# A change to a kernel

A Trainium2 kernel in Tile. Each change is traced through the code before it is run; then its result is given, and at the end why.

## The inputs

From the reference program:

~~~python
D_MODEL = 1024
BATCH = 1
SEQ = 1024
DEPTH = 2
DEC_BATCH = 8
DEC_SEQ = 8
PAST_LEN = 8192
PAGE_SIZE = 128
N_MIXERS = 2
N_A = (DEPTH + 1) // 2
N_B = DEPTH // 2
CONV_A = 3
CONV_B = 31
D_FF = ((8 * D_MODEL // 3 + 255) // 256) * 256
PLE_DIM = 256
RMS_EPS = 1e-6
LN_EPS = 1e-5
kernel_name = "hybrid_shortconv_conformer_decoder_step"
_first_inputs = setup_inputs
_narrow_inputs = setup_inputs
_drawn_inputs = setup_inputs
def setup_inputs(seed: int = 0) -> dict:
    key = jax.random.key(seed)
    ks = iter(jax.random.split(key, 40))
    f32 = jnp.float32
    D = D_MODEL
    def nrm(shape, scale):
        return jax.random.normal(next(ks), shape, f32) * scale
    def gain(shape):
        return 1.0 + nrm(shape, 0.01)
    return {
        "x_prompt": nrm((BATCH, SEQ, D), 1.0),
        "x_sample": nrm((DEC_BATCH, DEC_SEQ, D), 1.0),
        "p_prompt": nrm((DEPTH, BATCH, SEQ, PLE_DIM), 1.0),
        "p_sample": nrm((DEPTH, DEC_BATCH, DEC_SEQ, PLE_DIM), 1.0),
        "state_conv_a": nrm((N_A, DEC_BATCH, CONV_A - 1, D), 1.0),
        "state_conv_b": nrm((N_B, DEC_BATCH, CONV_B - 1, D), 0.5),
        "g_mix": gain((DEPTH, D)),
        "g_ffn": gain((DEPTH, D)),
        "g_ple": gain((DEPTH, D)),
        "g_final": gain((D,)),
        "a_w_in": nrm((N_A, D, 3 * D), D ** -0.5),
        "a_conv": nrm((N_A, CONV_A, D), CONV_A ** -0.5),
        "a_w_out": nrm((N_A, D, D), D ** -0.5),
        "b_w_pw1": nrm((N_B, D, 2 * D), D ** -0.5),
        "b_b_pw1": nrm((N_B, 2 * D), 0.01),
        "b_conv": nrm((N_B, CONV_B, D), CONV_B ** -0.5),
        "b_b_conv": nrm((N_B, D), 0.01),
        "b_ln_g": gain((N_B, D)),
        "b_ln_b": nrm((N_B, D), 0.01),
        "b_w_pw2": nrm((N_B, D, D), D ** -0.5),
        "b_b_pw2": nrm((N_B, D), 0.01),
        "ffn_w_gu": nrm((DEPTH, D, 2 * D_FF), D ** -0.5),
        "ffn_w_down": nrm((DEPTH, D_FF, D), D_FF ** -0.5),
        "ple_w_gate": nrm((DEPTH, D, D), D ** -0.5),
        "ple_w_proj": nrm((DEPTH, PLE_DIM, D), PLE_DIM ** -0.5),
    }
def setup_inputs(seed=0):
    import zlib
    import numpy as np
    out = dict(_first_inputs(seed))
    spreads = {}
    factors = {}
    for name, (base, spread) in spreads.items():
        noise = np.random.default_rng([zlib.crc32(name.encode()), seed]).standard_normal(out[name].shape)
        drawn = base * np.exp(spread * noise) if base else spread * noise
        out[name] = __import__('jax').numpy.asarray(drawn.astype(out[name].dtype))
    for name, factor in factors.items():
        out[name] = (out[name] * factor).astype(out[name].dtype)
    return out
def setup_inputs(seed=0):
    out = dict(_narrow_inputs(seed))
    wider = {'g_mix': 3.67,
     'g_ffn': 8.83,
     'g_ple': 12.0,
     'g_final': 6.4,
     'b_b_pw1': 5.84,
     'b_b_conv': 8.81,
     'b_ln_g': 12.0,
     'b_ln_b': 12.0,
     'b_b_pw2': 11.21}
    for name, times in wider.items():
        mean = out[name].mean()
        out[name] = (mean + times * (out[name] - mean)).astype(out[name].dtype)
    return out
def setup_inputs(seed=0):
    import zlib
    import numpy as np
    out = dict(_drawn_inputs(seed))
    spreads = {}
    factors = {'g_ple': 2.738}
    for name, (base, spread) in spreads.items():
        noise = np.random.default_rng([zlib.crc32(name.encode()), seed]).standard_normal(out[name].shape)
        drawn = base * np.exp(spread * noise) if base else spread * noise
        out[name] = __import__('jax').numpy.asarray(drawn.astype(out[name].dtype))
    for name, factor in factors.items():
        out[name] = (out[name] * factor).astype(out[name].dtype)
    return out
~~~

## The kernel

This version passes the check below. Parts that the changes do not touch are left out, as marked.

~~~python
from collections import deque
from contextlib import ExitStack
import numpy as np
import concourse.bacc as bacc
import concourse.bass as bass
import concourse.tile as tile
from concourse import mybir
from concourse._compat import with_exitstack
from concourse._compat import with_exitstack
from concourse._compat import with_exitstack
from concourse.bass_utils import run_bass_kernel_spmd
F32 = mybir.dt.float32
# ... lines 13 to 15 left out
PSUM = bass.MemoryType.PSUM
P = 128
D = 1024
KD = D // P
DFF = 2816
KF = DFF // P
PLE = 256
KP = PLE // P
SEQ = 1024
NS = 8
LS = 8
T = SEQ + NS * LS
CA = 3
CB = 31
HALF = 512
# ... lines 31 to 36 stand in the diff
    ("g_mix", 2 * KD), ("g_ffn", 2 * KD), ("g_ple", 2 * KD), ("g_final", KD),
    ("a_conv", CA * KD), ("b_b_pw1", 2 * KD), ("b_conv", CB * KD), ("b_b_conv", KD),
    ("b_ln_g", KD), ("b_ln_b", KD), ("b_b_pw2", KD),
):
    _V[_name] = _nv
    _nv += _n
NV = _nv
LA = CA - 1
LB = CB - 1
UA0_COLS = LA + SEQ + NS * (LA + LS)
SMP_A = LA + SEQ
UA_COLS = LB + HALF
UB_COLS = LB + HALF + NS * (LB + LS)
# ... lines 50 to 59 stand in the diff
GJ = Group(0, T, [(0, 288), (288, 512), (800, 288)], 224, 1536)
GA = Group(0, HALF, [(0, HALF)], 0, 512)
GB = Group(HALF, TB, [(0, TB // 2), (TB // 2, TB // 2)], HALF - TB // 2, 1024)
def hidden_order(split):
    starts = np.cumsum([0] + split).tolist()
    ops = [("up", i) for i in range(split[0])]
    for b, n in enumerate(split):
        nxt = range(starts[b + 1], starts[b + 2]) if b + 1 < len(split) else range(0)
        if len(nxt):
            ops.append(("up", nxt[0]))
        ops.append(("down", b, starts[b], n))
        ops += [("up", i) for i in nxt[1:]]
    return ops
def ple_order():
    ops = [("gate", 0), ("gate", 1), ("proj", 0)]
    for j in range(2, KD):
        ops += [("gate", j), ("proj", j - 1)]
    return ops + [("proj", KD - 1)]
def smp(a):
    return a.rearrange("p (s c) -> p s c", s=NS)
class Net:
    RAW, RING = 2, 3
    def __init__(self, ctx, tc, xT, wall, pT, sa, sb, vecs, yT, sa_p, sa_s, sb_p, sb_s):
        self.ctx, self.tc, self.nc = ctx, tc, tc.nc
# ... lines 84 to 95 stand in the diff
            t = self.pw.tile([P, KD * P], F32, name="wraw", tag="wraw", bufs=self.RAW)
            self.nc.sync.dma_start(t, self.wall[self.order[self.n_raw]])
            self.raw[self.n_raw] = t
            self.n_raw += 1
    def prep_to(self, n):
        nc = self.nc
        while self.n_prep < min(n, len(self.order)):
            u = self.n_prep
            self.fetch_to(u + 1)
            raw = self.raw.pop(u)
            hi = self.pw.tile([P, KD * P], F32R, name="whi", tag="whi", bufs=self.RING)
            lo = self.pw.tile([P, KD * P], F32R, name="wlo", tag="wlo", bufs=self.RING)
            nc.scalar.activation(hi, raw, AF.Copy)
            nc.gpsimd.tensor_tensor(lo, raw, hi.bitcast(F32), ALU.subtract)
            self.hi[u], self.lo[u] = hi, lo
            self.n_prep += 1
# ... lines 112 to 152 stand in the diff
    def split(self, dst, src, scale=None):
        nc = self.nc
        nc.scalar.activation(dst[:, 0], src, AF.Copy, scale=1.0 if scale is None else scale)
        if scale is None:
            nc.vector.tensor_tensor(dst[:, 1], src, dst[:, 0].bitcast(F32), ALU.subtract)
        else:
            nc.vector.scalar_tensor_tensor(
                dst[:, 1], src, scale, dst[:, 0].bitcast(F32), ALU.mult, ALU.subtract)
    def tmp(self, g, name="t"):
        return self.pt.tile([P, self.TW], F32, name=name, tag="t")[:, :g.n]
# ... lines 163 to 169 stand in the diff
        nc = self.nc
        acc = self.sqacc[:, g.off:g.off + g.n]
        if j == 0:
            nc.scalar.activation(acc, self.hs(g, j), AF.Square)
        else:
            sq = self.tmp(g, "sq")
            nc.scalar.activation(sq, self.hs(g, j), AF.Square)
            nc.gpsimd.tensor_tensor(acc, acc, sq, ALU.add)
    def ones_mm(self, ps, src):
        self.nc.tensor.matmul(ps, self.ones, src, start=True, stop=True)
    def rsqrt(self, v, out, g):
        nc = self.nc
        e = self.tmp(g, "nt")
        nc.scalar.activation(out, v, AF.Abs_reciprocal_sqrt)
        nc.vector.tensor_tensor(e, out, out, ALU.mult)
# ... lines 185 to 206 stand in the diff
    def add_h(self, g, j, ps, bias=None):
        h = self.hs(g, j)
        if bias is None:
# ... lines 210 to 233 stand in the diff
            q = self.tmp(g)
            for k in reversed(range(CA)):
                for o, i in ((q[:, :SEQ], u[:, k:k + SEQ]), (smp(q[:, SEQ:]), usm[:, :, k:k + LS])):
                    if k == CA - 1:
                        nc.scalar.activation(o, i, AF.Copy, scale=w[:, k:k + 1])
# ... lines 239 to 252 stand in the diff
                continue
            _, b, k0, n = op
# ... lines 255 to 267 stand in the diff
            t = self.tmp(g)
            def gate(ps):
                nc.vector.tensor_tensor(t, ps, r, ALU.mult)
                nc.scalar.activation(t, t, AF.Silu)
                nc.gpsimd.tensor_tensor(t, t, r, ALU.mult)
                self.after(bg)
            psg = self.item(g, y)
            if f == 0:
                psu = self.item(g, y, mid=lambda: self.rms(g))
                gate(psg)
            else:
                gate(psg)
                psu = self.item(g, y)
            nc.vector.tensor_tensor(t, psu, t, ALU.mult)
            a = self.pX.tile([P, 2, self.TW], F32R, name="act", tag="X")[:, :, :g.n]
            nc.scalar.activation(a[:, 0], t, AF.Copy)
# ... lines 284 to 310 stand in the diff
                ps = self.item(g, y, mid=(lambda: self.rms(g)) if j == 1 else None)
                if j == 0:
# ... lines 313 to 335 stand in the diff
            if g is GA:
                u = self.ua[j] = self.pua.tile([P, UA_COLS], F32, name=f"ua{j}")
                ub = self.ub[j] = self.pub.tile([P, UB_COLS], F32, name=f"ub{j}")
                nc.gpsimd.memset(u[:, :LB], 0.0)
                nc.sync.dma_start(ub[:, SMP_B:], self.sb[j])
            else:
                u = ub = self.ub[j]
            t = self.tmp(g)
            def gate(ps):
                nc.vector.tensor_tensor(t, ps, r, ALU.mult)
                nc.scalar.activation(t, t, AF.Sigmoid, bias=self.vec("b_b_pw1", KD + j))
                self.after(bg)
            psg = self.item(g, y)
            if j == 0:
                psa = self.item(g, y, mid=lambda: self.rms(g))
                gate(psg)
            else:
                gate(psg)
                psa = self.item(g, y)
            q = self.tmp(g)
            nc.vector.tensor_tensor(q, psa, r, ALU.mult)
            ba = self.vec("b_b_pw1", j)
            nc.vector.scalar_tensor_tensor(
                u[:, LB:LB + HALF], q[:, :HALF], ba, t[:, :HALF], ALU.add, ALU.mult)
            if g is GA:
                nc.scalar.activation(ub[:, :LB], u[:, HALF:], AF.Copy)
            else:
                ubs = smp(ub[:, SMP_B:])
                nc.vector.scalar_tensor_tensor(
                    ubs[:, :, LB:], smp(q[:, HALF:]), ba, smp(t[:, HALF:]), ALU.add, ALU.mult)
# ... lines 366 to 388 stand in the diff
            nc.scalar.activation(pr, u[:, k:k + HALF], AF.Copy, scale=w[:, k:k + 1])
            if i == 0:
# ... lines 391 to 438 stand in the diff
        nc = self.nc
        z = self.z(g, j)
# ... lines 441 to 448 stand in the diff
            self.pe_later.append([2, mean])
            return
        sq = self.tmp(g, "sq")
# ... lines 452 to 468 stand in the diff
        nc.vector.tensor_tensor(z, z, self.rs, ALU.mult)
        nc.scalar.activation(
# ... lines 471 to 485 stand in the diff
            h, h, self.vec("g_final", j), self.rg(g), ALU.mult, ALU.mult)
        self.nc.sync.dma_start(self.yT[j][:, g.off:g.off + g.n], h)
    def run(self):
        nc, tc, ctx = self.nc, self.tc, self.ctx
        def pool(name, c=ctx, side="left", space=None, bufs=1):
            kw = {} if space is None else {"space": space}
            return c.enter_context(tc.tile_pool(name=name, bufs=bufs, side=side, reuse_waits="tile", **kw))
        cst = pool("const")
        self.v = cst.tile([P, NV], F32, name="vecs_sb")
        self.ones = cst.tile([P, P], F32, name="ones")
        ph = pool("h")
        self.pw = pool("w")
        pst = pool("stat")
        self.r = pst.tile([P, T], F32, name="r")
# ... lines 500 to 603 stand in the diff
    BG_FFN = 3.0
@with_exitstack
def net(ctx, tc, *args):
    with tc.manual_schedule():
        Net(ctx, tc, *args).run()
_INS = ["xT", "wall", "pT", "sa", "sb", "vecs"]
_OUTS = {
    "yT": (KD, P, T), "sa_p": (KD, P, LA), "sa_s": (KD, P, NS * LA),
    "sb_p": (KD, P, LB), "sb_s": (KD, P, NS * LB),
}
def _blocks(w):
    k, m = w.shape
    return w.reshape(k // P, P, m // P, P).transpose(0, 2, 1, 3)
def _layout(i):
    f = {k: np.asarray(v) for k, v in i.items()}
    units = []
    def hidden(ups, down, split):
        for op in hidden_order(split):
            if op[0] == "up":
                for w, m in ups:
                    units.append(w[:, m + op[1]])
            else:
                _, _, k0, n = op
                units.append(down[k0:k0 + n].transpose(1, 0, 2, 3).reshape(-1, P, P))
# ... lines 628 to 649 stand in the diff
        return np.ascontiguousarray(x.T).reshape(-1, P, T)
    def state(s, n):
        pad = np.concatenate([s, np.zeros((NS, LS, D), s.dtype)], 1)
        return np.ascontiguousarray(pad.transpose(2, 0, 1)).reshape(KD, P, NS * (n + LS))
    def cols(v):
        return v.reshape(-1, P).T
    def taps(w):
        return w.reshape(-1, KD, P).transpose(2, 1, 0).reshape(P, -1)
    vecs = np.concatenate([
        cols(f["g_mix"]), cols(f["g_ffn"]), cols(f["g_ple"]), cols(f["g_final"]),
        taps(f["a_conv"]), cols(f["b_b_pw1"]), taps(f["b_conv"]), cols(f["b_b_conv"]),
        cols(f["b_ln_g"]), cols(f["b_ln_b"]), cols(f["b_b_pw2"])], 1)
    return {
        "xT": tokens(f["x_prompt"], f["x_sample"]),
        "wall": wall,
        "pT": np.stack([tokens(f["p_prompt"][l], f["p_sample"][l]) for l in range(2)]),
        "sa": state(f["state_conv_a"][0], LA),
        "sb": state(f["state_conv_b"][0], LB),
        "vecs": vecs,
    }
def kernel(**inputs):
# ... lines 671 to 677 left out
    y = np.ascontiguousarray(r["yT"].reshape(D, T).T)
    def state(s, n):
        return np.ascontiguousarray(s.reshape(D, -1, n).transpose(1, 2, 0))[None]
# ... lines 681 to 684 left out
~~~

## The check

Each version is built for the chip and then run in the instruction-level simulator with its race detector on. The run must end, and the outputs must be finite and agree with the reference within bounds. A version can fail by a data race, a semaphore race, a deadlock, NaN or inf, wrong values, a read of memory that it has not written, or a refusal by the build. The simulator fills memory that was never written with NaN and refuses most reads of bytes that still belong to an earlier tile. Tile gives a tile its slot at its first write; tiles of one tag take their slots in the order in which the code first writes them, while other ready work may be reordered; a deadlock over slots is found when the kernel is built. The race detector takes semaphore waits and drains, with what follows from them, as order. Queue order serves between TensorE's matmuls and transposes, except in the row-tile case below; on another engine it does not order a compute instruction's write after an earlier compute instruction's read, whatever the distance. It also counts as data races, when nothing orders them, two engines on one PSUM bank and 32-partition quadrant, reads included; two matmuls from different row tiles of one tiling mode into one bank and quadrant; and two Pool instructions in which different Q7 cores both read or both write the same 16 partitions, the cores being counted from each operand's start partition. A wait on an engine's compute instruction covers its earlier compute instructions. Most reads of SBUF or PSUM bytes last written under another tensor's name are refused, padding included.

## Change 1, to the kernel above

~~~diff
--- before.py
+++ after.py
@@ -31,6 +31,8 @@
 TB = T - HALF
 RMS_EPS = 1e-6
 LN_EPS = 1e-5
+POOL_TAPS = 7
+HALF_TILE = 9.0
 _V = {}
 _nv = 0
 for _name, _n in (
@@ -50,10 +52,11 @@
 SMP_B = LB + HALF
 FFN_SPLIT = [3, 2, 2, 3, 3, 3, 3, 3]
 MIX_SPLIT = [2, 3, 3]
-N_UNITS_0 = 4 * KD + 3 * KF + KD + 2
+N_UNITS_0 = 4 * KD + 3 * KF
+N_PLE = KD + KP
 N_PW1 = 2 * KD
-N_UNITS_1 = KD + 3 * KF + KD + 2
-N_UNITS = N_UNITS_0 + N_PW1 + N_UNITS_1
+N_UNITS_1 = KD + 3 * KF + KD
+N_UNITS = N_UNITS_0 + N_PLE + N_PW1 + KP + N_UNITS_1
 class Group:
     def __init__(self, off, n, chunks, base, width):
         self.off, self.n, self.chunks, self.base, self.width = off, n, chunks, base, width
@@ -84,12 +87,16 @@
         self.xT, self.wall, self.pT, self.sa, self.sb, self.vecs = xT, wall, pT, sa, sb, vecs
         self.yT, self.sa_p, self.sa_s, self.sb_p, self.sb_s = yT, sa_p, sa_s, sb_p, sb_s
         first = list(range(N_UNITS_0))
-        pw1 = list(range(N_UNITS_0, N_UNITS_0 + N_PW1))
-        rest = list(range(N_UNITS_0 + N_PW1, N_UNITS))
-        self.order = first + pw1 + pw1 + rest + rest
+        middle = list(range(N_UNITS_0, N_UNITS_0 + N_PLE + N_PW1))
+        proj = list(range(middle[-1] + 1, N_UNITS - N_UNITS_1))
+        rest = list(range(N_UNITS - N_UNITS_1, N_UNITS))
+        self.order = first + 2 * middle + proj + 2 * rest
         self.raw, self.hi, self.lo = {}, {}, {}
         self.n_raw = self.n_prep = self.blk = 0
         self.bg = deque()
+        self.shift_late = True
+        self.lanes = [deque(), deque()]
+        self.lane_cost = [0.0, HALF_TILE]
         self.pe_later = []
     def fetch_to(self, n):
         while self.n_raw < min(n, len(self.order)):
@@ -112,41 +119,72 @@
             self.fetch_to(u + 1 + self.RAW)
             self.hi.pop(u - self.RING, None)
             self.lo.pop(u - self.RING, None)
-    def item(self, g, rhs, mid=None):
-        nc = self.nc
-        ps = self.pps.tile([P, g.width], F32, name="ps", tag="ps")
+    def block(self, g, ps, blk, x, first, last):
+        u, s = divmod(blk, KD)
+        whi = self.hi[u][:, s * P:(s + 1) * P]
+        wlo = self.lo[u][:, s * P:(s + 1) * P]
+        for i, (w, part) in enumerate(((whi, 0), (whi, 1), (wlo, 0))):
+            for c, n in g.chunks:
+                self.nc.tensor.matmul(
+                    ps[:, g.base + c:g.base + c + n], w, x[:, part, c:c + n],
+                    start=(first and i == 0), stop=(last and i == 2),
+                )
+    def psum(self, g):
+        return self.pps.tile([P, g.width], F32, name="ps", tag="ps")
+    def item(self, g, rhs, mid=None, at=4):
+        ps = self.psum(g)
         for k, x in enumerate(rhs):
-            u, s = divmod(self.blk, KD)
+            self.prep_to(self.blk // KD + self.RING)
+            self.block(g, ps, self.blk, x, k == 0, k == len(rhs) - 1)
             self.blk += 1
-            self.prep_to(u + self.RING)
-            whi = self.hi[u][:, s * P:(s + 1) * P]
-            wlo = self.lo[u][:, s * P:(s + 1) * P]
-            for w, part in ((whi, 0), (whi, 1), (wlo, 0)):
-                for c, n in g.chunks:
-                    nc.tensor.matmul(
-                        ps[:, g.base + c:g.base + c + n], w, x[:, part, c:c + n],
-                        start=(k == 0 and w is whi and part == 0),
-                        stop=(k == len(rhs) - 1 and w is wlo),
-                    )
-            if mid is not None and k == 0:
+            if mid is not None and k == at:
                 mid()
         return ps[:, g.base:g.base + g.n]
-    def after(self, budget=0.0):
+    def pair(self, g, rhs):
+        ps = [self.psum(g) for _ in range(2)]
+        self.prep_to(self.blk // KD + self.RING)
+        for k, x in enumerate(rhs):
+            for i in range(2):
+                self.block(g, ps[i], self.blk + i * len(rhs) + k, x, k == 0, k == len(rhs) - 1)
+        self.blk += 2 * len(rhs)
+        return [p[:, g.base:g.base + g.n] for p in ps]
+    def later(self):
         for e in list(self.pe_later):
             e[0] -= 1
             if e[0] <= 0:
                 self.pe_later.remove(e)
                 e[1]()
-        while budget > 0 and self.bg:
-            cost, fn = self.bg.popleft()
-            fn()
-            budget -= cost
+    def next_bg(self):
+        if self.bg:
+            return self.bg.popleft()
+        live = [i for i in range(2) if self.lanes[i]]
+        if not live:
+            return None
+        if len(live) == 1:
+            i = live[0]
+            self.lane_cost[1 - i] = max(self.lane_cost[1 - i], self.lane_cost[i] - HALF_TILE)
+        else:
+            i = 0 if self.lane_cost[0] <= self.lane_cost[1] else 1
+        step = self.lanes[i].popleft()
+        self.lane_cost[i] += step[0]
+        return step
+    def after(self, budget=0.0):
+        self.later()
+        while budget > 0:
+            step = self.next_bg()
+            if step is None:
+                break
+            step[1]()
+            budget -= step[0]
     def drain(self):
-        while self.bg or self.pe_later:
-            while self.pe_later:
-                self.pe_later.pop(0)[1]()
-            if self.bg:
-                self.bg.popleft()[1]()
+        while True:
+            step = self.next_bg()
+            if step is not None:
+                step[1]()
+            elif self.pe_later:
+                self.later()
+            else:
+                break
     def vec(self, name, j, n=1):
         c = _V[name] + j * n
         return self.v[:, c:c + n]
@@ -163,7 +201,10 @@
     def hs(self, g, j):
         return self.h[j][:, g.off:g.off + g.n]
     def norm_split(self, g, j, gain):
-        y = self.pY.tile([P, 2, self.TW], F32R, name="hn", tag="Y")[:, :, :g.n]
+        if self.pYA is not None and g is GA:
+            y = self.pYA.tile([P, 2, HALF], F32R, name="hna", tag="YA")
+        else:
+            y = self.pY.tile([P, 2, self.YW], F32R, name="hn", tag="Y")[:, :, :g.n]
         self.split(y, self.hs(g, j), gain)
         return y
     def norm_stat(self, g, j):
@@ -185,22 +226,24 @@
         nc.vector.tensor_tensor(e, e, v, ALU.mult)
         nc.vector.tensor_scalar(e, e, -0.5, 1.5, ALU.mult, ALU.add)
         nc.vector.tensor_tensor(out, out, e, ALU.mult)
-    def sum_p(self, g, src):
-        ps = self.pm.tile([P, 1024], F32, name="st", tag="st", bufs=1)
+    def sum_p(self, g, src, use):
         for c, n in g.chunks:
-            self.ones_mm(ps[:, g.base + c:g.base + c + n], src[:, c:c + n])
-        return ps[:, g.base:g.base + g.n]
+            ps = self.pps.tile([P, self.PSW], F32, name="ps", tag="ps")[:, :n]
+            self.ones_mm(ps, src[:, c:c + n])
+            use(ps, slice(c, c + n))
     def rms(self, g):
         nc = self.nc
         v = self.tmp(g, "nv")
         sq = self.sqacc[:, g.off:g.off + g.n]
+        def use(ps, c):
+            nc.vector.tensor_scalar(v[:, c], ps, 1.0 / D, RMS_EPS, ALU.mult, ALU.add)
         if g is GJ:
             for c, n, tag in ((0, 512, "m1"), (512, 512, "m2"), (1024, 64, "m1")):
                 ps = self.pps.tile([P, 512], F32, name="st", tag=tag, bufs=1)[:, :n]
                 self.ones_mm(ps, sq[:, c:c + n])
-                nc.vector.tensor_scalar(v[:, c:c + n], ps, 1.0 / D, RMS_EPS, ALU.mult, ALU.add)
+                use(ps, slice(c, c + n))
         else:
-            nc.vector.tensor_scalar(v, self.sum_p(g, sq), 1.0 / D, RMS_EPS, ALU.mult, ALU.add)
+            self.sum_p(g, sq, use)
         self.rsqrt(v, self.rg(g), g)
     def rg(self, g):
         return self.r[:, g.off:g.off + g.n]
@@ -210,24 +253,30 @@
             self.nc.vector.tensor_tensor(h, ps, h, ALU.add)
         else:
             self.nc.vector.scalar_tensor_tensor(h, ps, bias, h, ALU.add, ALU.add)
-    def mixer_a(self):
+    def mixer_a(self, y):
         nc = self.nc
         g = GJ
-        y = self.y
         r = self.rg(g)
+        self.r2 = self.pu0.tile([P, T], F32, name="r2", bufs=1)
         acts = {}
         def up(f):
-            u = self.pt.tile([P, UA0_COLS], F32, name="u0", tag="u0", bufs=2)
+            u = self.pu0.tile([P, UA0_COLS], F32, name="u0", tag="u0")
             nc.gpsimd.memset(u[:, 0:LA], 0.0)
             nc.sync.dma_start(u[:, SMP_A:], self.sa[f])
             usm = smp(u[:, SMP_A:])
-            psc = self.item(g, y)
-            psh = self.item(g, y, mid=(lambda: self.rms(g)) if f == 0 else None)
+            if f == 0:
+                psc, psh = self.pair(g, y)
+            else:
+                psc, psh = self.item(g, y), self.item(g, y)
             t = self.tmp(g)
-            nc.vector.tensor_tensor(t, psc, r, ALU.mult)
-            nc.gpsimd.tensor_tensor(t, t, r, ALU.mult)
+            nc.scalar.activation(t, psc, AF.Copy)
             nc.vector.tensor_tensor(u[:, LA:LA + SEQ], psh[:, :SEQ], t[:, :SEQ], ALU.mult)
             nc.vector.tensor_tensor(usm[:, :, LA:], smp(psh[:, SEQ:]), smp(t[:, SEQ:]), ALU.mult)
+            if f == 0:
+                psb = self.item(g, y, mid=lambda: self.rms(g), at=0)
+                nc.vector.tensor_tensor(self.r2, r, r, ALU.mult)
+            for o, i in ((u[:, LA:LA + SEQ], self.r2[:, :SEQ]), (usm[:, :, LA:], smp(self.r2[:, SEQ:]))):
+                nc.gpsimd.tensor_tensor(o, o, i, ALU.mult)
             nc.sync.dma_start(self.sa_p[f], u[:, SEQ:SEQ + LA])
             nc.sync.dma_start(smp(self.sa_s[f]), usm[:, :, LS:])
             w = self.vec("a_conv", f, CA)
@@ -239,14 +288,16 @@
                     else:
                         nc.vector.scalar_tensor_tensor(o, i, w[:, k:k + 1], o, ALU.mult, ALU.add)
             nc.gpsimd.tensor_tensor(q, q, r, ALU.mult)
-            psb = self.item(g, y)
+            if f:
+                psb = self.item(g, y)
             nc.vector.tensor_tensor(q, psb, q, ALU.mult)
             a = self.pX.tile([P, 2, T], F32R, name="act", tag="X")
             self.split(a, q)
             acts[f] = a
-        self.hidden(g, MIX_SPLIT, up, acts, 0, "g_ffn", 0)
-    def hidden(self, g, split, up, acts, layer, gain, bg):
-        self_y = []
+        return self.hidden(g, MIX_SPLIT, up, acts, 0, "g_ffn")
+    def hidden(self, g, split, up, acts, layer, gain, bg=0.0, swap=lambda: None, groups=None):
+        groups = groups or [g]
+        out = {q: [] for q in groups}
         for op in hidden_order(split):
             if op[0] == "up":
                 up(op[1])
@@ -255,13 +306,15 @@
             for j in range(KD):
                 self.add_h(g, j, self.item(g, [acts[k0 + i] for i in range(n)]))
                 if b == len(split) - 1:
-                    self_y.append(self.norm_split(g, j, self.vec(gain, layer * KD + j)))
+                    if j == 0:
+                        swap()
+                    for q in groups:
+                        out[q].append(self.norm_split(q, j, self.vec(gain, layer * KD + j)))
                     self.norm_stat(g, j)
                 self.after(bg * n / KD)
-        self.y = self_y
-    def ffn(self, g, layer, bg=0.0):
-        nc = self.nc
-        y = self.y
+        return [out[q] for q in groups]
+    def ffn(self, g, layer, y, bg=0.0, **kw):
+        nc = self.nc
         r = self.rg(g)
         acts = {}
         def up(f):
@@ -284,27 +337,31 @@
             nc.vector.tensor_tensor(a[:, 1], t, a[:, 0].bitcast(F32), ALU.subtract)
             self.after(bg)
             acts[f] = a
-        self.hidden(g, FFN_SPLIT, up, acts, layer, "g_ple", bg)
-    def ple(self, g, layer, ahead=None, done=None, bg=0.0):
-        nc = self.nc
-        y = self.y
-        p, t = [], {}
-        r = self.rg(g)
+        return self.hidden(g, FFN_SPLIT, up, acts, layer, "g_ple", bg, **kw)
+    def load_p(self, g, layer, pool):
+        p = []
         for k in range(KP):
             raw = self.tmp(g, "praw")
-            nc.sync.dma_start(raw, self.pT[layer, k][:, g.off:g.off + g.n])
-            p.append(self.pX.tile([P, 2, self.TW], F32R, name="p", tag="X")[:, :, :g.n])
+            self.nc.sync.dma_start(raw, self.pT[layer, k][:, g.off:g.off + g.n])
+            p.append(pool.tile([P, 2, self.TW], F32R, name="p", tag="X")[:, :, :g.n])
             self.split(p[k], raw)
-        def gate(j, ps):
-            t[j] = self.tmp(g)
-            nc.vector.tensor_tensor(t[j], ps, r, ALU.mult)
-            nc.scalar.activation(t[j], t[j], AF.Sigmoid)
+        return p
+    def gate(self, g, ps):
+        t = self.tmp(g)
+        self.nc.vector.tensor_tensor(t, ps, self.rg(g), ALU.mult)
+        self.nc.scalar.activation(t, t, AF.Sigmoid)
+        return t
+    def ple0(self, g, y, pool, bg=0.0):
+        nc = self.nc
+        out, t = [], {}
+        p = self.load_p(g, 0, pool)
+        norm = lambda j: out.append(self.norm_split(g, j, self.vec("g_mix", KD + j)))
         def proj(j, ps):
             nc.vector.tensor_tensor(t[j], ps, t[j], ALU.mult)
             nc.vector.tensor_tensor(self.hs(g, j), self.hs(g, j), t.pop(j), ALU.add)
+            if j >= KD - 2:
+                norm(j)
             self.norm_stat(g, j)
-            if done is not None:
-                done(j)
         held = None
         for op, j in ple_order():
             if op == "gate":
@@ -313,23 +370,58 @@
                     held = ps
                     continue
                 if j == 1:
-                    gate(0, held)
-                gate(j, ps)
-                self.after(bg)
+                    t[0] = self.gate(g, held)
+                t[j] = self.gate(g, ps)
+                self.after(bg if j < KD - 1 else 0.0)
             else:
                 ps = self.item(g, p)
                 if j == KD - 2:
                     held = ps
                     continue
                 if j == KD - 1:
-                    if ahead is not None:
-                        ahead()
+                    for k in range(KD - 2):
+                        norm(k)
                     proj(KD - 2, held)
                 proj(j, ps)
+                self.after(bg / 3)
+        return out
+    def proj1(self, p, bg):
+        nc = self.nc
+        for j in range(KD):
+            self.pp[j] = self.pd.tile([P, T], F32, name=f"pp{j}")
+            for g in (GA, GB):
+                ps = self.item(g, p[g])
+                if g is GA:
+                    self.blk -= KP
+                t = self.tmp(g)
+                nc.scalar.activation(t, ps, AF.Copy)
+                nc.sync.dma_start(self.pp[j][:, g.off:g.off + g.n], t)
                 self.after(bg)
-    ACT_TAPS = 2
-    POOL_TAPS = 6
-    def pw1(self, g, y, bg):
+    def ple1(self, g, y, bg=0.0):
+        nc = self.nc
+        def load(j):
+            t = self.ppl.tile([P, TB], F32, name="pl", tag="pl", bufs=3)[:, :g.n]
+            nc.sync.dma_start(t, self.pp[j][:, g.off:g.off + g.n])
+            return t
+        def evac(j, ps):
+            t = self.gate(g, ps)
+            nc.gpsimd.tensor_tensor(t, t, pl.pop(j), ALU.mult)
+            nc.vector.tensor_tensor(self.hs(g, j), self.hs(g, j), t, ALU.add)
+            self.norm_stat(g, j)
+        pl = {j: load(j) for j in range(2)}
+        held = None
+        for j in range(KD):
+            if j + 2 < KD:
+                pl[j + 2] = load(j + 2)
+            ps = self.item(g, y, mid=(lambda: self.rms(g)) if j == 1 else None)
+            if j == 0:
+                held = ps
+                continue
+            if j == 1:
+                evac(0, held)
+            evac(j, ps)
+            self.after(bg)
+    def pw1(self, g, y, bg, done=None):
         nc = self.nc
         r = self.rg(g)
         for j in range(KD):
@@ -366,23 +458,25 @@
                 nc.sync.dma_start(self.sb_p[j], ub[:, SMP_B - LB:SMP_B])
                 nc.sync.dma_start(smp(self.sb_s[j]), ubs[:, :, LS:])
             if g is GA:
-                self.conv(g, j)
+                self.conv(g, j, done if j == KD - 1 else None)
             self.after(bg)
-    def conv(self, g, j):
+    def conv(self, g, j, done=None):
         nc = self.nc
         u = self.ua[j] if g is GA else self.ub[j]
         w = self.vec("b_conv", j, CB)
+        b = self.vec("b_b_conv", j)
         z = u[:, LB:LB + HALF]
+        us = smp(u[:, SMP_B:]) if g is GB else None
         st = {}
-        bg = self.bg.append
-        pool = list(range(self.ACT_TAPS, self.ACT_TAPS + self.POOL_TAPS))
-        rest = list(range(self.ACT_TAPS + self.POOL_TAPS, CB))
+        lane = self.lanes[j % 2].append
+        pool = list(range(1, 1 + POOL_TAPS))
+        rest = list(range(1 + POOL_TAPS, CB))
         def begin():
-            st["acc"] = [
-                self.pm.tile([P, HALF], F32, name="acc", tag=m, bufs=1) for m in ("m1", "m2")]
-            nc.scalar.activation(
-                st["acc"][0], u[:, 0:HALF], AF.Identity, scale=w[:, 0:1], bias=self.vec("b_b_conv", j))
-            nc.scalar.activation(st["acc"][1], u[:, 1:1 + HALF], AF.Copy, scale=w[:, 1:2])
+            st["acc"] = self.pm.tile([P, HALF], F32, name="acc", tag=f"m{j % 2}", bufs=1)
+            nc.scalar.activation(st["acc"], u[:, 0:HALF], AF.Identity, scale=w[:, 0:1], bias=b)
+            if g is GB:
+                st["sm"] = self.pc.tile([P, NS, LS], F32, name="accs", tag=f"accs{j % 2}", bufs=1)
+                nc.scalar.activation(st["sm"], us[:, :, 0:LS], AF.Identity, scale=w[:, 0:1], bias=b)
         def pool_tap(i):
             k = pool[i]
             pr = self.pc.tile([P, HALF], F32, name="prod", tag="prod" if i else "accp", bufs=2)
@@ -391,48 +485,40 @@
                 st["pool"] = pr
             else:
                 nc.gpsimd.tensor_tensor(st["pool"], st["pool"], pr, ALU.add)
-            if i == len(pool) - 1 and j:
-                nc.gpsimd.tensor_tensor(st["pool"], st["pool"], self.c[:, :HALF], ALU.subtract)
-        def tap(i):
-            k, acc = rest[i], st["acc"][i % 2]
-            nc.vector.scalar_tensor_tensor(acc, u[:, k:k + HALF], w[:, k:k + 1], acc, ALU.mult, ALU.add)
+        def tap(k):
+            nc.vector.scalar_tensor_tensor(
+                st["acc"], u[:, k:k + HALF], w[:, k:k + 1], st["acc"], ALU.mult, ALU.add)
+        def sample_tap(k):
+            nc.vector.scalar_tensor_tensor(
+                st["sm"], us[:, :, k:k + LS], w[:, k:k + 1], st["sm"], ALU.mult, ALU.add)
+        def shift():
+            while self.shift_late:
+                self.later()
+            nc.gpsimd.tensor_tensor(st["pool"], st["pool"], self.c[:, :HALF], ALU.subtract)
         def end():
-            nc.vector.tensor_tensor(st["pool"], st["acc"][1], st["pool"], ALU.add)
-            nc.vector.tensor_tensor(z, st["acc"][0], st["pool"], ALU.add)
-        bg((0.1, begin))
-        for i in range(len(rest)):
+            nc.vector.tensor_tensor(z, st["acc"], st["pool"], ALU.add)
+            if g is GB:
+                zs = smp(u[:, SMP_B:SMP_B + NS * LS])
+                if j:
+                    nc.vector.tensor_tensor(zs, st["sm"], smp(self.c[:, HALF:TB]), ALU.subtract)
+                else:
+                    nc.vector.tensor_copy(zs, st["sm"])
+        lane((0.1, begin))
+        for i, k in enumerate(rest):
             if i % 3 == 0 and i // 3 < len(pool):
-                bg((0.1, lambda i=i // 3: pool_tap(i)))
-            bg((0.7, lambda i=i: tap(i)))
-        bg((1.4, end))
+                lane((0.1, lambda i=i // 3: pool_tap(i)))
+            if i == len(rest) - 1 and j:
+                lane((0.0, shift))
+            lane((0.7, lambda k=k: tap(k)))
+            if g is GB:
+                lane((0.2, lambda k=k: sample_tap(k)))
         if g is GB:
-            self.conv_sample(j)
-        bg((0.1, lambda: self.ln_stats(g, j)))
-    def conv_sample(self, j):
-        nc = self.nc
-        u = self.ub[j]
-        w = self.vec("b_conv", j, CB)
-        us = smp(u[:, SMP_B:])
-        st = {}
-        def begin():
-            st["acc"] = [self.pc.tile([P, NS, LS], F32, name="accs", tag=f"accs{i}", bufs=1) for i in range(2)]
-            nc.scalar.activation(
-                st["acc"][0], us[:, :, 0:LS], AF.Identity, scale=w[:, 0:1], bias=self.vec("b_b_conv", j))
-            nc.scalar.activation(st["acc"][1], us[:, :, 1:1 + LS], AF.Copy, scale=w[:, 1:2])
-        def tap(k):
-            acc = st["acc"][k % 2]
-            nc.vector.scalar_tensor_tensor(
-                acc, us[:, :, k:k + LS], w[:, k:k + 1], acc, ALU.mult, ALU.add)
-        def end():
-            z = u[:, SMP_B:SMP_B + NS * LS]
-            flat = [a.rearrange("p s c -> p (s c)") for a in st["acc"]]
-            if j:
-                nc.vector.tensor_tensor(flat[1], flat[1], self.c[:, HALF:TB], ALU.subtract)
-            nc.vector.tensor_tensor(z, flat[0], flat[1], ALU.add)
-        self.bg.append((0.1, begin))
-        for k in range(2, CB):
-            self.bg.append((0.25, lambda k=k: tap(k)))
-        self.bg.append((0.3, end))
+            for k in pool:
+                lane((0.3, lambda k=k: sample_tap(k)))
+        lane((0.8, end))
+        lane((0.1, lambda: self.ln_stats(g, j)))
+        if done is not None:
+            lane((0.1, done))
     def z(self, g, j):
         return (self.ua if g is GA else self.ub)[j][:, LB:LB + g.n]
     def ln_stats(self, g, j):
@@ -441,8 +527,10 @@
         if j == 0:
             self.s1, self.s2, self.c = (
                 self.pc.tile([P, TB], F32, name=n, tag=n, bufs=1)[:, :g.n] for n in ("s1", "s2", "c"))
+            self.shift_late = True
             def mean():
-                nc.scalar.activation(self.c, self.sum_p(g, z), AF.Copy, scale=1.0 / P)
+                self.shift_late = False
+                self.sum_p(g, z, lambda ps, c: nc.scalar.activation(self.c[:, c], ps, AF.Copy, scale=1.0 / P))
                 nc.gpsimd.tensor_tensor(z, z, self.c, ALU.subtract)
                 nc.scalar.activation(self.s2, z, AF.Square)
                 nc.scalar.activation(self.s1, z, AF.Copy)
@@ -452,17 +540,22 @@
         nc.scalar.activation(sq, z, AF.Square)
         nc.gpsimd.tensor_tensor(self.s1, self.s1, z, ALU.add)
         nc.gpsimd.tensor_tensor(self.s2, self.s2, sq, ALU.add)
-    def ln_factors(self, g):
+    def ln_factors(self, g, then):
         nc = self.nc
         mu = self.mu = self.pc.tile([P, TB], F32, name="mu", tag="c", bufs=1)[:, :g.n]
         rs = self.rs = self.pc.tile([P, TB], F32, name="rs", tag="rs", bufs=1)[:, :g.n]
-        v, e = self.tmp(g, "nv"), self.tmp(g, "nm")
-        nc.vector.tensor_scalar(mu, self.sum_p(g, self.s1), 1.0 / D, None, ALU.mult)
-        nc.vector.tensor_tensor(e, mu, mu, ALU.mult)
-        nc.vector.scalar_tensor_tensor(v, self.sum_p(g, self.s2), 1.0 / D, e, ALU.mult, ALU.subtract)
-        nc.vector.tensor_scalar(v, v, LN_EPS, None, ALU.add)
-        self.rsqrt(v, rs, g)
-    def ln_apply(self, g, j, pool, tag):
+        def one():
+            self.sum_p(g, self.s1, lambda ps, c: nc.vector.tensor_scalar(mu[:, c], ps, 1.0 / D, None, ALU.mult))
+        def two():
+            v, e = self.tmp(g, "nv"), self.tmp(g, "nm")
+            nc.vector.tensor_tensor(e, mu, mu, ALU.mult)
+            self.sum_p(g, self.s2, lambda ps, c: nc.vector.scalar_tensor_tensor(
+                v[:, c], ps, 1.0 / D, e[:, c], ALU.mult, ALU.subtract))
+            nc.vector.tensor_scalar(v, v, LN_EPS, None, ALU.add)
+            self.rsqrt(v, rs, g)
+            then()
+        self.pe_later += [[2, one], [4, two]]
+    def ln_apply(self, g, j, pool, tag, out):
         nc = self.nc
         z = self.z(g, j)
         nc.gpsimd.tensor_tensor(z, z, self.mu, ALU.subtract)
@@ -471,15 +564,15 @@
             z, z, AF.Silu, scale=self.vec("b_ln_g", j), bias=self.vec("b_ln_b", j))
         a = pool.tile([P, 2, TB], F32R, name="cact", tag=tag)[:, :, :g.n]
         self.split(a, z)
-        self.cact.append(a)
-    def pw2(self, g, bg=0.0, mid=None):
-        x, y = self.cact, []
+        out.append(a)
+    def pw2(self, g, x, bg=0.0, mid=None):
+        y = []
         for j in range(KD):
             self.add_h(g, j, self.item(g, x, mid=mid if j == 1 else None), self.vec("b_b_pw2", j))
             y.append(self.norm_split(g, j, self.vec("g_ffn", KD + j)))
             self.norm_stat(g, j)
             self.after(bg)
-        self.y = y
+        return y
     def final(self, g, j):
         h = self.hs(g, j)
         self.nc.vector.scalar_tensor_tensor(
@@ -500,104 +593,108 @@
         self.sqacc = pst.tile([P, T], F32, name="sqacc")
         self.h = {}
         nc.vector.memset(self.ones, 1.0)
+        nc.sync.dma_start(self.v, self.vecs)
         for j in range(KD):
             self.h[j] = ph.tile([P, T], F32, name=f"h{j}")
             nc.sync.dma_start(self.h[j], self.xT[j])
             if j == 0:
-                nc.sync.dma_start(self.v, self.vecs)
                 self.fetch_to(self.RAW)
-        c_x, c_y, c_t, c_ps = (ExitStack() for _ in range(4))
-        self.TW = T
+        c_x, c_y, c_t, c_u, c_ps = (ExitStack() for _ in range(5))
+        self.TW = self.YW = T
+        self.pYA = None
         self.pps = pool("ps_j", c_ps, space=PSUM, bufs=2)
         self.pY = pool("y_j", c_y, side="right", bufs=KD)
-        self.pX = pool("x_j", c_x, side="right", bufs=4)
+        self.pX = pool("x_j", c_x, bufs=4)
         self.pt = pool("t_j", c_t, bufs=4)
-        self.y = []
+        self.pu0 = pool("u0", c_u, bufs=2)
+        y = []
         for j in range(KD):
-            self.y.append(self.norm_split(GJ, j, self.vec("g_mix", j)))
+            y.append(self.norm_split(GJ, j, self.vec("g_mix", j)))
             if j == 0:
-                self.prep_to(1)
+                self.prep_to(2)
             self.norm_stat(GJ, j)
-        self.mixer_a()
-        self.ffn(GJ, 0)
-        ya, yb = [], []
+        [y] = self.mixer_a(y)
+        c_u.close()
         c_ya = ExitStack()
-        def split_a(j):
-            y = self.pYA.tile([P, 2, HALF], F32R, name="hna", tag="YA")
-            self.split(y, self.hs(GA, j), self.vec("g_mix", KD + j))
-            ya.append(y)
-        def split_b(j):
-            y = self.pY.tile([P, 2, TB], F32R, name="hnb", tag="Y")
-            self.split(y, self.hs(GB, j), self.vec("g_mix", KD + j))
-            yb.append(y)
-        def ahead():
-            c_x.close()
+        def swap():
             c_y.close()
+            self.YW = TB
             self.pY = pool("y", side="right", bufs=KD)
             self.pYA = pool("y_a", c_ya, side="right", bufs=KD)
-            for j in range(KD - 2):
-                split_a(j)
-        self.ple(GJ, 0, ahead, lambda j: split_a(j) if j >= KD - 2 else None)
+        ya, yb = self.ffn(GJ, 0, y, swap=swap, groups=[GA, GB])
         c_t.close()
+        c_x.close()
         c_ps.close()
         self.TW = TB
-        c_ps, c_m, c_ua, c_x = (ExitStack() for _ in range(4))
+        c_m, c_ua, c_p, c_ps = (ExitStack() for _ in range(4))
         self.pm = pool("ps_m", c_m, space=PSUM)
-        self.pps = pool("ps_a0", c_ps, space=PSUM, bufs=4)
+        self.pd = pool("dram", space=bass.MemoryType.DRAM)
+        self.pp = {}
         self.pub = pool("ub")
         self.pc = pool("conv")
-        self.pt = pool("t", bufs=5)
+        self.pt = pool("t", bufs=self.T_BUFS)
+        self.pps = pool("ps_a0", c_ps, space=PSUM, bufs=6)
+        self.PSW = GA.width
+        ya = self.ple0(GA, ya, pool("p", c_p, bufs=2))
+        c_p.close()
         self.pua = pool("ua", c_ua)
         self.ua, self.ub = {}, {}
-        for j in range(KD):
-            self.bg.append((0.7, lambda j=j: split_b(j)))
-        self.pw1(GA, ya, self.BG_PW1A)
-        assert len(yb) == KD
+        cact = []
+        def apply_a(part=range(4)):
+            for j in part:
+                self.bg.append((1.3, lambda j=j: self.ln_apply(GA, j, self.pX, "C" if j < 4 else "X", cact)))
+        self.pw1(GA, ya, self.BG_PW1A, lambda: self.ln_factors(GA, apply_a))
         c_ya.close()
-        self.pX = pool("x", side="right", bufs=4)
+        self.pYA = None
         c_ps.close()
         c_ps = ExitStack()
-        self.pps = pool("ps_b0", c_ps, space=PSUM, bufs=2)
-        self.cact = []
-        self.bg.append((9.0, lambda: self.pe_later.append([1, lambda: self.ln_factors(GA)])))
-        for j in range(KD):
-            self.bg.append((1.3, lambda j=j: self.ln_apply(GA, j, self.pX, "X" if j < 4 else "C")))
+        self.pX = pool("x", side="right", bufs=4)
+        self.pps = pool("ps_b0", c_ps, space=PSUM, bufs=3)
+        self.PSW = GB.width
+        yb = self.ple0(GB, yb, self.pX, bg=self.BG_PLE)
+        p = {g: self.load_p(g, 1, self.pX) for g in (GA, GB)}
         self.pw1(GB, yb, self.BG_PW1B)
+        self.proj1(p, self.BG_PROJ)
+        self.drain()
+        apply_a(range(4, KD))
         self.drain()
         c_ua.close()
         c_ps.close()
         c_ps = ExitStack()
-        self.pps = pool("ps_a", c_ps, space=PSUM, bufs=4)
-        px2 = pool("x2")
+        self.pps = pool("ps_a", c_ps, space=PSUM, bufs=6)
+        self.PSW = GA.width
+        px2 = self.ppl = pool("x2")
+        cact_b = []
+        def apply_b():
+            for j in range(KD - 2):
+                self.bg.append((1.3, lambda j=j: self.ln_apply(
+                    GB, j, *((self.pX, "C") if j < 4 else (px2, f"x{j}")), cact_b)))
         for j in range(KD):
-            self.conv(GB, j)
-        x_a = self.cact
-        self.bg.append((9.0, lambda: self.pe_later.append([1, lambda: self.ln_factors(GB)])))
-        cact_b = []
-        for j in range(KD - 2):
-            self.bg.append((1.3, lambda j=j: self.ln_apply(GB, j, *((self.pX, "C") if j < 4 else (px2, f"x{j}")))))
-        self.pw2(GA, self.BG_PW2)
-        self.cact = []
-        self.ffn(GA, 1, self.BG_FFN)
+            self.conv(GB, j, (lambda: self.ln_factors(GB, apply_b)) if j == KD - 1 else None)
+        y = self.pw2(GA, cact, self.BG_PW2)
+        [y] = self.ffn(GA, 1, y, self.BG_FFN)
         self.drain()
-        self.ple(GA, 1)
         for j in range(KD - 2, KD):
-            self.ln_apply(GB, j, self.pX, "X")
+            self.bg.append((1.3, lambda j=j: self.ln_apply(GB, j, self.pX, "X", cact_b)))
+        self.ple1(GA, y, bg=1.3)
+        self.drain()
         c_ps.close()
         c_m.close()
-        self.pps = pool("ps_b", space=PSUM, bufs=3)
-        self.pm = pool("ps_mb", space=PSUM)
+        self.pps = pool("ps_b", space=PSUM, bufs=4)
+        self.PSW = GB.width
         def factors_a():
             self.rms(GA)
             for j in range(KD):
                 self.bg.append((0.7, lambda j=j: self.final(GA, j)))
-        self.pw2(GB, 1.0, mid=factors_a)
-        self.drain()
-        self.ffn(GB, 1)
-        self.ple(GB, 1)
+        y = self.pw2(GB, cact_b, 1.0, mid=factors_a)
+        [y] = self.ffn(GB, 1, y, 1.0)
+        self.ple1(GB, y)
         self.rms(GB)
         for j in range(KD):
             self.final(GB, j)
+    T_BUFS = 5
+    BG_PLE = 4.0
+    BG_PROJ = 2.0
     BG_PW1A = 3.6
     BG_PW1B = 4.2
     BG_PW2 = 2.5
@@ -628,22 +725,22 @@
     def ffn(layer):
         gu = _blocks(f["ffn_w_gu"][layer])
         hidden([(gu, 0), (gu, KF)], _blocks(f["ffn_w_down"][layer]), FFN_SPLIT)
-    def ple(layer):
-        ws = {"gate": _blocks(f["ple_w_gate"][layer]), "proj": _blocks(f["ple_w_proj"][layer])}
-        for op, j in ple_order():
-            units.append(ws[op][:, j])
+    gate = [_blocks(w) for w in f["ple_w_gate"]]
+    proj = [_blocks(w) for w in f["ple_w_proj"]]
     w_in = _blocks(f["a_w_in"][0])
     hidden([(w_in, KD), (w_in, 2 * KD), (w_in, 0)], _blocks(f["a_w_out"][0]), MIX_SPLIT)
     ffn(0)
-    ple(0)
+    for op, j in ple_order():
+        units.append((gate if op == "gate" else proj)[0][:, j])
     w1 = _blocks(f["b_w_pw1"][0])
     for j in range(KD):
         units += [w1[:, KD + j], w1[:, j]]
+    units += [proj[1][:, j] for j in range(KD)]
     w2 = _blocks(f["b_w_pw2"][0])
     for j in range(KD):
         units.append(w2[:, j])
     ffn(1)
-    ple(1)
+    units += [gate[1][:, j] for j in range(KD)]
     wall = np.concatenate(units, 0).reshape(N_UNITS, KD, P, P).transpose(0, 2, 1, 3).reshape(N_UNITS, P, KD * P)
     def tokens(prompt, sample):
         x = np.concatenate([prompt.reshape(SEQ, -1), sample.reshape(NS * LS, -1)], 0)
~~~

### Trace

1. Hunks in order.
- Constants: `POOL_TAPS`, `HALF_TILE`, new unit counts.
- `order`: `first + 2 * middle + proj + 2 * rest`; two conv lanes.
- `item` splits into `block`/`psum`; `mid` moves to `at=4`; `pair` is new; `later`, `next_bg`, `after`, `drain` change.
- `norm_split` picks tag "YA" or "Y"; `sum_p` uses tag "ps" per chunk.
- `mixer_a` gains `r2` and pool `u0`; `hidden` gains `groups` and `swap`.
- `ple` becomes `ple0`, `proj1` (DRAM tiles `pp{j}`) and `ple1` (tag "pl", 3 slots).
- `conv` has one accumulator per lane, `m0`/`m1`, plus `accs0`/`accs1`; `ln_factors` is staged in `pe_later`.
- `run` changes pools; `_layout` changes the unit order.

2. Weight units. `first` is 32 + 66 = 98 units. Each pass of `middle` is ple0, 64 gate blocks plus 16 projection blocks, hence 10 units, followed by 16 units of pw1. `proj` is 8 x 2 blocks = 2 units. `rest` is 8 + 66 + 8 = 82. `_layout` appends them in that order. The calls run ple0(GA), pw1(GA), ple0(GB), pw1(GB), proj1, then pw2/ffn/ple1 twice, which matches. In `proj1`, `self.blk -= KP` rewinds two blocks, and 2 divides 8, so no unit is crossed backwards. The counts agree.

3. `pair`. By blk 0 `prep_to(3)` has units 0 to 2 prepared in the 3-slot ring. Blocks 0..7 come from unit 0 and 8..15 from unit 1. The next item calls `prep_to(5)`, whose new tiles follow the pair's matmuls. PSUM: two tiles of 1536 fp32, 3 banks each, plus m1 and m2, make 8 banks. `psb` reuses a slot released by the copy of `psc` or the multiply of `psh`, neither of which needs `r`.

4. Mixer arithmetic. The old u was psh*psc*r*r. The new code multiplies PSUM data first and then by `r2`, over `u[:, LA:LA + SEQ]` and `usm[:, :, LA:]`, leaving state and zero columns alone. `self.r2` is written by `tensor_tensor(self.r2, r, r)` after `mid` has run rms. GpSimd sees only SBUF. Values agree up to rounding.

5. SBUF. Fixed: h 34816, const 2016, w 32768, stat 8704, total 78304. Joint phase: y 69632, x 34816, t 17408, u0 8896 + 4352, total 213408 bytes. That is above 212992, the usable figure the Trainium skill's SBUF page gives approximately. Does it refuse? The passing version's pw1(GB) holds 78304 + ub 27136 + conv 17920 + t 11520 + ua 17408 + y 36864 + x 36864 = 226016 bytes and builds, so the applicable limit is at least that. The new version's same phase also totals 226016. Pool x2 is 9216 + pl 6912 = 16128, below the departed ua. It fits.

6. Pool stacks. Left: x_j, t_j, u0 close as u0, t_j, x_j. Later p closes before ua opens. Right: `swap` closes y_j and opens y (36864) and y_a (32768), exactly y_j's 69632, after the last reader of the old y was written. ple0(GA) writes YA again only at proj KD-1, after all eight gate items. Each of these orders is consistent.

7. PSUM phases. m0 and m1 take 2 banks. ps_a0: 6 x 1; ps_b0: 3 x 2; ps_a: 6 x 1; ps_b: 4 x 2 after `c_m.close()`. Each totals 8. In ps_b0, rms(GB) inside an item has one held tile, the open item, and chunk 1 in the third slot. Does chunk 2 deadlock? `use(ps, ...)` for chunk 1 precedes chunk 2's matmul and needs nothing held, so it frees a slot. In ps_b all four fit. Chunks of 288 or 512 columns start at column 0 and stay within one bank.

8. Lanes. `while self.shift_late: self.later()` never ends if `mean` is not queued. GA conv cost is 0.1 + 0.7 + 16.1 + 0.8 + 0.1 = 17.8. Lane 0 finishes conv 0 at 17.8; lane 1, starting at 9, reaches shift at 25.2, so `ln_stats(0)` comes first. For GB the flag is stale False until `ln_stats(0)`. Lanes start near 71.2 and 80.2; conv 0 costs 24.4 and ends at 95.6, while conv 1's shift stands at 100.8. Conv 7 ends at 177.8, conv 6 at 168.8, so `done` sees all statistics. Both loops terminate in the intended order.

9. Conv contents. Tap 0 is in `begin`, 1..7 in `pool_tap`, 8..30 on DVE; i = 0, 3, ..., 18 gives all seven `pool_tap` steps before shift. Sample taps cover 8..30 and then 1..7, and `zs` is written only in `end`. The j = 0 subtraction happens in `mean`. Tags accp (2) and m0/m1 serve one conv per lane.

10. X and C slots. ple0(GB) takes two X; layer-1 p takes four, the last two after ple0(GB)'s matmuls. `apply_a` writes four C first, then X after proj1. `apply_b` writes C after pw2(GA). Tiles 6 and 7 use X after ffn(GA) ends. `mu` replaces `c` under one tag after the last shift. Temporaries: two live gates in ple0 plus v and e are within 5.

11. `ple1` slots. At j = 1 pl 0, 1 and 2 are live because evac(0) is held, and `pl[j + 2] = load(j + 2)` wants a fourth with `bufs=3`. Is this a cycle? load(3) waits on the sync queue for evac(0). evac(0) needs pl 0 (loaded), the j = 0 PSUM and r from the j = 1 item. That item's weights were prepared two units earlier, and the raw tile it converts was fetched at unit U-2, before load(3). Only the fetch for U+4 queues behind load(3). No edge returns, provided other engines proceed past a waiting DMA.

12. DRAM round trip. Both halves of `pp[j]` are written by `proj1` before any load in ple1, as tracked tiles, and each load takes `g.off:g.off + g.n`. No unwritten column is read.

13. Statistics. ffn(GJ) writes sqacc for all columns; GA's work touches only its own 512, so ple0(GB) still finds GB's sums. All `mid` items have 8 operands, so `k == 4` is reached.

14. No failure follows from the printed lines. The riskiest new access is the fourth "pl" load in `ple1`, closed by `evac(0, held)` depending on nothing behind it in the sync queue. The forecast is a pass, with a slot deadlock as the remaining doubt.

Verdict before the run: it passes the check (chance of passing: 75 in 100).

### Result

The version passed the check.

## Why change 1 passed

A near version deadlocked:

~~~text
DeadlockException: Deadlock detected!
Tile cact_11732 (needed by I-11733, InstActivation from kernel.py::193) is waiting for a slot of tag 'X' of pool 'x' (bufs=4); all of that tag's slots are held by p_10567, p_10572, p_10577, p_10582.
Tile ps_11797 (needed by I-11798, InstMatmult from kernel.py::128) is waiting for a slot of tag 'ps' (without tag= or offset=, a tile's tag is its name) of pool 'ps_b0' (bufs=3); all of that tag's slots are held by ps_11754, ps_11770, ps_11787.
[cut]
~~~

From that version to this one:

~~~diff
--- before.py
+++ after.py
@@ -641,6 +641,6 @@
         self.ua, self.ub = {}, {}
         cact = []
-        def apply_a():
-            for j in range(KD):
+        def apply_a(part=range(4)):
+            for j in part:
                 self.bg.append((1.3, lambda j=j: self.ln_apply(GA, j, self.pX, "C" if j < 4 else "X", cact)))
         self.pw1(GA, ya, self.BG_PW1A, lambda: self.ln_factors(GA, apply_a))
@@ -656,4 +656,6 @@
         self.pw1(GB, yb, self.BG_PW1B)
         self.proj1(p, self.BG_PROJ)
+        self.drain()
+        apply_a(range(4, KD))
         self.drain()
         c_ua.close()
~~~

The easiest place to break is tag X of pool `x`. It has four slots, and `p = {g: self.load_p(g, 1, self.pX) for g in (GA, GB)}` fills all four with `p` tiles. Their last readers are the matmuls of `proj1`, issued after `pw1(GB, ...)`.

For GA, `ln_apply` for j of 4 and up also wants tag X. In the near version `apply_a` queued all eight applications. `next_bg` serves `self.bg` first, so the fifth came out before `proj1` had finished. The message shows that state: `cact_11732` waits for tag X while four `p` tiles hold every slot, and a matmul waits for tag ps with all three slots held. The likely cycle is that the waiting activation stands in ScalarE's order before evacuations that free PSUM, while the matmuls that would release `p` stand behind the blocked one.

Here `part=range(4)` limits the early run to tag C, and `apply_a(range(4, KD))` comes only after `self.proj1(p, self.BG_PROJ)` and a drain. Every reader of `p` then precedes the first new X write. The deciding rule, from the code and the message, is that a slot's release must not lie behind the write that needs it. The near version gave no program, so nothing of it reaches a chip; the pass settles nothing there either.

The trace in hindsight. The forecast was right. Step 10 decided it with "then X after proj1", but named neither the four held slots as a cycle nor the drain between `proj1` and `apply_a(range(4, KD))`.

Step 8 is false in numbers. "conv 0 costs 24.4" should be 17.8 + 4.6 + 2.1 = 24.5, so "ends at 95.6" is 95.7. "80.2" omits the 0.1 of `done` and should be 80.3, so the shift at "100.8" is 100.9. "Conv 7 ends at 177.8" is 178.3 before the GB `done`, and "conv 6 at 168.8" is 169.2. The order it drew still holds.

The pass settles, for the build and simulator, the doubts about SBUF room, the fourth pl load and the loop over `shift_late`.

To carry over. When queued background work is moved or its tags are shared, check that each slot the work needs is free or has a holder whose last reader does not stand behind that work. Here that meant comparing the `X` tiles of `load_p`, read in `proj1`, with the `ln_apply` steps that `pw1` could pop.
